# A change to a kernel

A Trainium2 kernel in raw Bass. Each change is traced through the code before it is run; then its result is given, and at the end why.

## The inputs

From the reference program:

~~~python
D_MODEL = 1024
BATCH = 1
SEQ = 512
DEPTH = 2
N_A_LAYERS = DEPTH // 2
N_B_LAYERS = DEPTH - N_A_LAYERS
HEAD_DIM = 64
SB_HEADS = D_MODEL // HEAD_DIM
NSA_HEADS = D_MODEL // HEAD_DIM
NSA_KV_GROUPS = 4
NSA_HPG = NSA_HEADS // NSA_KV_GROUPS
CMP_LEN = 32
CMP_STRIDE = 16
CMP_HIDDEN = 256
SEL_LEN = 64
SEL_TOPK = 16
WINDOW = 512
D_FF = 4 * D_MODEL
ROPE_THETA = 500000.0
ROT_DIM = HEAD_DIM // 4
Q_BLOCK = 128
NORM_EPS = 1e-5
NEG = -1e30
FORCED_SCORE = 1e6
DEPTH_2 = 1
MIX_WIDTH = D_MODEL
SWA_Q_HEADS = 8
SWA_KV_HEADS = 2
SWA_GROUP = SWA_Q_HEADS // SWA_KV_HEADS
WINDOW_2 = 128
BLOCK = 128
DIFF_HEADS = 4
DIFF_VDIM = 2 * HEAD_DIM
SWA_Q_COLS = SWA_Q_HEADS * HEAD_DIM
SWA_KV_COLS = SWA_KV_HEADS * HEAD_DIM
DIFF_QK_COLS = DIFF_HEADS * 2 * HEAD_DIM
DIFF_V_COLS = DIFF_HEADS * DIFF_VDIM
IN_COLS = SWA_Q_COLS + 2 * SWA_KV_COLS + 2 * DIFF_QK_COLS + DIFF_V_COLS
SWA_OUT = SWA_Q_HEADS * HEAD_DIM
DIFF_OUT = DIFF_HEADS * DIFF_VDIM
MEM_LEN = 256
CROSS_HEADS = 4
def setup_inputs(seed=0):
    out = dict(first_inputs(seed))
    for name, value in second_inputs(seed + 1).items():
        if name != "x":
            out[name + "_2"] = value
    return out
def setup_inputs(seed=0):
    import zlib
    import numpy as np
    out = dict(_drawn_inputs(seed))
    spreads = {}
    factors = {'kv_norm': 8.0,
     'nsa_gate_b': 4.53,
     'g_mix_2': 4.641,
     'sinks_2': 8.0,
     'lambda_q1_2': 6.379,
     'lambda_k1_2': 4.569,
     'lambda_k2_2': 4.039,
     'g_diff_2': 5.433,
     'g_cross_2': 8.0,
     'g_mem_2': 8.0,
     'g_mlp_2': 10.011,
     'g_final_2': 8.33}
    for name, (base, spread) in spreads.items():
        noise = np.random.default_rng([zlib.crc32(name.encode()), seed]).standard_normal(out[name].shape)
        drawn = base * np.exp(spread * noise) if base else spread * noise
        out[name] = __import__('jax').numpy.asarray(drawn.astype(out[name].dtype))
    for name, factor in factors.items():
        out[name] = (out[name] * factor).astype(out[name].dtype)
    return out
~~~

## The kernel

This version passes the check below. Parts that the changes do not touch are left out, as marked.

~~~python
import concourse.bass as bass
from concourse import mybir
from concourse.alu_op_type import AluOpType as ALU
from contextlib import ExitStack
import numpy as np
F32 = mybir.dt.float32
F32R = mybir.dt.float32r
I32 = mybir.dt.int32
ACT = mybir.ActivationFunctionType
AXL = mybir.AxisListType
P = 128
S = 512
D = 1024
KT = D // P
QT = S // P
MEM = 256
HD = 64
BLK = 256
CH = 4
NCMP = 31
# ... lines 21 to 23 left out
BIG = 3e38
# ... lines 25 to 35 left out
NBLK = 0
# ... lines 37 to 40 left out
def build_program(nc, dram, out):
    b = FIRST
    with ExitStack() as ctx:
        base = [(nc.sbuf_base + 63) // 64 * 64]
        def place(name, shape, dt=F32, at=None):
            size = 4 * int(np.prod(shape[1:]))
            size = (size + 31) // 32 * 32
            if at is None:
                at = base[0]
                base[0] += size
            return nc.alloc_sbuf_tensor_at(name, shape, dt, offset=at)
        def sem(name):
            return ctx.enter_context(nc.semaphore(name))
        KB = 1024
        x = place("x_res", [P, KT, S])
        HOFF = base[0]
        h_hi = place("h_hi", [P, KT, S], F32R)
        h_lo = place("h_lo", [P, KT, S], F32R)
        w_raw = place("w_raw", [P, 2, KT, BLK])
        w_hi = place("w_hi", [P, 2, KT, BLK], F32R)
        w_lo = place("w_lo", [P, 2, KT, BLK], F32R)
        OOFF = base[0]
        o_hi = place("o_hi", [P, KT, S], F32R)
        o_lo = place("o_lo", [P, KT, S], F32R)
        AOFF = base[0]
        base[0] += 48 * KB
        NOFF = base[0]
        nrm = place("nrm", [P, 2, S])
        rstd = place("rstd", [P, S])
        XOFF = base[0]
# ... lines 71 to 99 left out
        rcol = place("rcol", [P, QT])
        gain12 = place("gain12", [P, KT])
        hid_buf = place("hid_buf", [P, 2, S], at=NOFF)
        lamw = place("lamw", [P, 4, HD], at=AOFF + 32 * KB)
        lams = place("lams", [P, 8], at=AOFF + 34 * KB)
        lamp = place("lamp", [P, HD], at=AOFF + 35 * KB)
        assert base[0] <= nc.sbuf_usable_end, (base[0], nc.sbuf_usable_end)
        sb_qk = place("sb_qk", [P, 24, S], at=AOFF)
        left = place("left", [P, 3, 2, 5 * P], at=HOFF)
        leftT = place("leftT", [P, 2, 2, 5 * P], at=HOFF + 15 * KB)
        v_steps = place("v_steps", [P, 2, QT, P], at=HOFF + 25 * KB)
# ... lines 111 to 116 stand in the diff
        k_slc = place("k_slc", [P, 4, S], at=AOFF + 32 * KB)
        k_win = place("k_win", [P, 4, S], at=AOFF + 40 * KB)
        q_plain = place("q_plain", [P, KT, S], at=AOFF)
        q_rot = place("q_rot", [P, KT, S], at=AOFF + 16 * KB)
        n_probs = place("n_probs", [P, 4, 2, 5 * P], at=HOFF)
        n_probsT = place("n_probsT", [P, 2, 2, 5 * P], at=HOFF + 20 * KB)
        cmpT = place("cmpT", [P, 2, S], at=NOFF + KB)
        cstat = place("cstat", [P, 4, 16], at=NOFF)
        cpre, cwork, cexpb = (place("c" + n, [P, 2 * BLK], at=OOFF + 2 * i * KB) for i, n in enumerate(("pre", "work", "expb")))
        cact = place("cact", [P, 2, 4 * NCMP], at=OOFF + 6 * KB)
        cval = place("cval", [P, 2, 4, 4, NCP], at=OOFF + 16 * KB)
        gates_T = place("gates_T", [P, S], at=OOFF + 24 * KB)
        rope_t = place("rope_t", [P, 2, S], at=NOFF)
        angle = place("angle", [P, 2, S], at=OOFF + 8 * KB)
# ... lines 131 to 150 left out
        x_probsT = place("x_probsT", [P, 2, 2, S], at=AOFF + 40 * KB)
        macc = place("macc", [P, MEM], at=AOFF)
        msq = place("msq", [P, MEM], at=AOFF + 2 * KB)
        mrstd = place("mrstd", [P, MEM], at=AOFF + KB)
        ps = ctx.enter_context(nc.psum_tensor("ps", [P, 8, S], F32))
        flat = ps[:, :, :].rearrange("p a b -> p (a b)")
        raw_landed = [sem("raw_landed0"), sem("raw_landed1")]
        hi_ready, split_ready = sem("hi_ready"), sem("split_ready")
        tile_done, tile_free = sem("tile_done"), sem("tile_free")
        x_landed = [sem("x_landed%d" % i) for i in range(4)]
        first_landed, const_landed, mem_landed, pos_landed = sem("first_landed"), sem("const_landed"), sem("mem_landed"), sem("pos_landed")
        out_stored, shifted, dup_k, dup_a = sem("out_stored"), sem("shifted"), sem("dup_k"), sem("dup_a")
        sq_ready, acc_ready, sum_done = sem("sq_ready"), sem("acc_ready"), sem("sum_done")
        std_ready, rstd_ready, rhi_ready, r_ready = sem("std_ready"), sem("rstd_ready"), sem("rhi_ready"), sem("r_ready")
# ... lines 165 to 171 stand in the diff
            "s", "mx", "nm", "p", "rc", "pn", "t", "c0", "c1", "pv", "ohi", "olo"))
        n_s, n_mx, n_nm, n_p, n_rc, n_pn, n_pv, n_ohi, n_olo = (sem("n_" + n) for n in (
            "s", "mx", "nm", "p", "rc", "pn", "pv", "ohi", "olo"))
        n_t, n_c0, n_c1 = sem("n_t"), sem("n_c0"), sem("n_c1")
        b_added, b_hi, b_split, half_ready, cgel, cexp, ccmp, ccmp_done = (sem("c_" + n) for n in (
            "add", "bhi", "bsplit", "half", "gel", "exp", "cmp", "done"))
        cturned = sem("c_turned")
        rope_mm, rope_a, rope_b, rope_ready = sem("rope_mm"), sem("rope_a"), sem("rope_b"), sem("rope_ready")
        gsum, gexp, g_ready, lam_s, lam_e, consts_ready = sem("gsum"), sem("gexp"), sem("g_ready"), sem("lam_s"), sem("lam_e"), sem("consts_ready")
        trig_v, trig_a = sem("trig_v"), sem("trig_a")
        r_swapped, r_parts, r_turned = sem("r_swapped"), sem("r_parts"), sem("r_turned")
        f_s, f_mx, f_low, f_bias, f_snk, f_p, f_den, f_rc, f_scaled, f_a, f_t, f_c0, f_c1, f_pv, f_hi, f_lo = (sem("f_" + n) for n in (
            "s", "mx", "low", "bias", "snk", "p", "den", "rc", "scaled", "a", "t", "c0", "c1", "pv", "hi", "lo"))
        d_od, d_squared, d_summed, d_std, d_rstd, d_scaled, d_turned, d_hi, d_lo = (sem("d_" + n) for n in (
            "od", "squared", "summed", "std", "rstd", "scaled", "turned", "hi", "lo"))
        def wait(eng, s, value):
            if not isinstance(value, int) or value > 0:
                eng.wait_ge(s, value)
        def f32(ap):
            return ap.bitcast(F32)
# ... lines 192 to 198 left out
        NORMS = dict(
            mix0=norm(None, [x_split(g_of("mix0"))], [(x, S, None, acc)], "T"),
            mlp0=norm(b["sb_o"], [x_split(g_of("mlp0"))], [(x, S, None, acc)], "T"),
            kv=norm(b["kv"] - 4, [x_split(g_of("kv"))], [(x, S, None, acc)], "TN"),
            mlp1=norm(b["nsa_o"], [x_split(g_of("mlp1"))], [(x, S, None, acc)], "T"),
            mix2=norm(b["in"] - 4, [x_split(gain12)], [(x, S, None, acc), (x, S, g_of("final1"), acc2)], "double"),
            mem=norm(None, [], [], "memory"),
            cross=norm(b["out"], [x_split(g_of("cross"))], [(x, S, None, acc)], "T"),
            mlp2=norm(b["co"], [x_split(g_of("mlp2"))], [(x, S, None, acc)], "T"),
            final2=norm(NBLK - 4, [], [(x, S, None, acc)], "T"))
        counts = [0, 0, 0]
        for i, k in enumerate(NORMS.values()):
            k.update(i=i, h0=counts[0], s0=counts[1], a0=counts[2])
            counts[0] += KT * len(k["splits"])
# ... lines 213 to 222 stand in the diff
                act.activation(hi[:, t, 0:n], src[:, t, :], ACT.Copy, scale=g[:, t:t + 1]).then_inc(hhi_ready, 1)
            m = len(k["squares"])
            for p, (src, n, g, into) in enumerate(k["squares"] if squares else []):
                if t > 0:
                    wait(act, acc_ready, k["a0"] + m * (t - 1) + p)
                act.activation((into if t == 0 else sq)[:, 0:n], src[:, t, :], ACT.Square,
                               scale=1.0 if g is None else g[:, t:t + 1]).then_inc(sq_ready, 1)
        def vector_tile(dve, name, t, squares=True, splits=True):
            k = NORMS[name]
            m = len(k["splits"])
            for p, (src, n, g, hi, lo) in enumerate(k["splits"] if splits else []):
                dve.wait_ge(hhi_ready, k["h0"] + m * t + p + 1)
                dve.scalar_tensor_tensor(out=lo[:, t, 0:n], in0=src[:, t, :], scalar=g[:, t:t + 1], in1=f32(hi[:, t, 0:n]),
                                         op0=ALU.mult, op1=ALU.subtract).then_inc(h_ready, 1)
            m = len(k["squares"])
            for p, (src, n, g, into) in enumerate(k["squares"] if squares else []):
                dve.wait_ge(sq_ready, k["s0"] + m * t + p + 1)
                if t > 0:
                    wait(dve, acc_ready, k["a0"] + m * (t - 1) + p)
                    dve.tensor_tensor(into[:, 0:n], into[:, 0:n], sq[:, 0:n], ALU.add).then_inc(acc_ready, 1)
            if k["parts"] == "double" and t == KT - 1:
                dve.wait_ge(acc_ready, k["a1"] - 1)
                dve.scalar_tensor_tensor(out=acc2, in0=acc, scalar=EPS, in1=acc2, op0=ALU.mult, op1=ALU.add).then_inc(acc_ready, 1)
        def scalar_memory(act, first, n):
            for t in range(first, first + n):
                act.wait_ge(mem_landed, 16)
                act.activation(m_hi[:, t, :], mem[:, t, :], ACT.Copy, scale=g_of("mem")[:, t:t + 1]).then_inc(mem_hi, 1)
                wait(act, mem_added, t - 1)
                act.activation((macc if t == 0 else msq)[:, :], mem[:, t, :], ACT.Square).then_inc(mem_squared, 1)
        def vector_memory(dve, first, n):
            for t in range(first, first + n):
                dve.wait_ge(mem_hi, t + 1)
                dve.scalar_tensor_tensor(out=m_lo[:, t, :], in0=mem[:, t, :], scalar=g_of("mem")[:, t:t + 1], in1=f32(m_hi[:, t, :]),
                                         op0=ALU.mult, op1=ALU.subtract).then_inc(mem_split, 1)
                dve.wait_ge(mem_squared, t + 1)
                if t > 0:
                    wait(dve, mem_added, t - 1)
                    dve.tensor_tensor(macc[:, :], macc[:, :], msq[:, :], ALU.add).then_inc(mem_added, 1)
        MEMORY_TILES = {0: (0, 2), 1: (2, 3), 2: (5, 3)}
        def tensor_root(pe, name):
            k = NORMS[name]
            wait(pe, std_ready, k["i"])
            if k["parts"] == "memory":
                pe.wait_ge(mem_added, KT - 1)
                columns, tokens = macc, 2
            else:
                pe.wait_ge(acc_ready, k["a1"])
                mm = pe.matmul(ps[:, 4, :], ones[:, :], acc, start=True, stop=True)
                columns, tokens = acc, QT
# ... lines 272 to 280 left out
        def scalar_root(act, name):
            k = NORMS[name]
            if name == "mix0":
                for t in range(KT):
                    scalar_tile(act, name, t, splits=False)
            act.wait_ge(sum_done, k["i"] + 1)
            root = lambda dst, src, e=0: act.activation(dst, src, ACT.Sqrt, bias=eps_c[:, e:e + 1], scale=1.0 / D)
            if k["parts"] == "double":
                root(sq, ps[:, 4, :])
                root(rcol[:, :], ps[:, 6, 0:QT], 1)
                root(rstd[:, :], ps[:, 5, :], 1).then_inc(std_ready, 1)
                return
            if k["parts"] == "memory":
                root(mrstd[:, :], ps[:, 5, 0:MEM])
                root(rcol[:, 0:2], ps[:, 6, 0:2]).then_inc(std_ready, 1)
                return
            if k["parts"] == "TN":
                root(rcol[:, :], ps[:, 6, 0:QT])
            root(rstd[:, :], ps[:, 4, :]).then_inc(std_ready, 1)
        def vector_root(dve, name):
            k = NORMS[name]
            if name == "mix0":
                for t in range(KT):
                    vector_tile(dve, name, t, splits=False)
            dve.wait_ge(std_ready, k["i"] + 1)
            if k["parts"] != "T":
                n = 2 if k["parts"] == "memory" else QT
                dve.reciprocal(rcol[:, 0:n], rcol[:, 0:n])
            r = mrstd if k["parts"] == "memory" else rstd
            dve.reciprocal(r[:, :], r[:, :]).then_inc(rstd_ready, 1)
            dve.wait_ge(rstd_ready, k["i"] + 1)
# ... lines 312 to 318 left out
        def vector_place(dve, name, root, first=0, n=KT):
# ... lines 320 to 331 left out
        def block_steps(eng, n, step, ahead=0):
# ... lines 333 to 343 left out
        def scalar_split(act, blk, par, half):
            act.wait_ge(raw_landed[par], 16 * half + 16)
            wait(act, tile_done, 2 * blk - 2)
            act.activation(w_hi[:, par, :, :], w_raw[:, par, :, :], ACT.Copy).then_inc(hi_ready, 1)
        def vector_split(dve, blk, par):
            dve.wait_ge(hi_ready, blk + 1)
            dve.tensor_tensor(w_lo[:, par, :, :], w_raw[:, par, :, :], f32(w_hi[:, par, :, :]), ALU.subtract).then_inc(split_ready, 1)
# ... lines 351 to 358 left out
        def three(pe, o, l_hi, l_lo, r_hi, r_lo, first, last):
            pe.matmul(o, l_hi, r_hi, start=first, stop=False)
            pe.matmul(o, l_hi, r_lo, start=False, stop=False)
            return pe.matmul(o, l_lo, r_hi, start=False, stop=last)
        def tensor_block_T(pe, blk, par, r_hi, r_lo, n, ready=None, tiles=(0, 1), root=None, order=tuple(range(KT)), last=None, inner=None):
            pe.wait_ge(split_ready, blk + 1)
            for j in tiles:
                if inner is not None and j == 1:
                    inner(pe)
                pe.wait_ge(tile_free, 2 * blk + j + 1)
                for k in order:
                    if last is not None and j == 0 and k in last:
                        last[k]()
                    if ready is not None and j == 0:
                        wait(pe, *(ready(k) if callable(ready) else (ready[0], ready[1] + ready[2] * k + 1)))
                    w = slice(j * P, j * P + P)
                    mm = three(pe, ps[:, 2 * par + j, 0:n], w_hi[:, par, k, w], w_lo[:, par, k, w],
                               r_hi[:, k, 0:n], r_lo[:, k, 0:n], k == order[0], k == order[-1])
                mm.then_inc(tile_done, 1)
                if root is not None and j == (NORMS[root]["parts"] == "double"):
                    tensor_root(pe, root)
        def tensor_block_N(pe, blk, par, plan):
            a_hi, a_lo = (m_hi, m_lo) if plan is MEMORY else (h_hi, h_lo)
            pe.wait_ge(split_ready, blk + 1)
            for j, parts in plan:
                pe.wait_ge(tile_free, 2 * blk + j + 1)
# ... lines 385 to 389 left out
                mm.then_inc(tile_done, 1)
# ... lines 391 to 393 left out
        def ready(name, split=0):
            return (h_ready, NORMS[name]["h0"] + split, len(NORMS[name]["splits"]))
# ... lines 396 to 398 left out
        def tensor_linear_T(pe, first, n, r_hi, r_lo, tokens=S, ready=None, root=None, between=None, order=tuple(range(KT)), last=None):
            def step(i, u):
                head = isinstance(i, int) and i + u == 0
# ... lines 402 to 406 left out
        def tensor_linear_N(pe, first, n, plan, between=None):
# ... lines 408 to 411 left out
        def scalar_linear(act, first, n, root=None, between=None):
# ... lines 413 to 418 left out
        def vector_linear(dve, first, n, evacuate, root=None, between=None):
            def step(i, u):
# ... lines 421 to 423 left out
                for j in (0, 1):
                    dve.wait_ge(tile_done, 2 * (first + 2 * i + u) + j + 1)
                    evacuate(i, u, j, 2 * ((first + u) % 2) + j).then_inc(tile_free, 1)
# ... lines 427 to 436 left out
        def vector_residual(dve, name):
            first = NORMS[name]["first"]
            for q in range(4):
                next_split(dve, "vector", first, 0, q)
                for j in (0, 1):
                    t = 2 * q + j
                    dve.wait_ge(tile_done, 2 * first + t + 1)
                    dve.tensor_tensor(x[:, t, :], ps[:, 2 * ((first + q) % 2) + j, :], x[:, t, :], ALU.add).then_inc(tile_free, 1)
                    vector_tile(dve, name, t)
                if name == "cross" and q in MEMORY_TILES:
                    vector_memory(dve, *MEMORY_TILES[q])
        def to_T(dve, dst, n=S, root=rstd):
            return lambda i, u, j, bank: dve.tensor_tensor(dst[:, 4 * i + 2 * u + j, 0:n], ps[:, bank, 0:n], root[:, 0:n], ALU.mult)
        def to_N(dve, dst):
            def evacuate(i, u, j, bank):
                return dve.tensor_tensor(dst[:, 2 * j:2 * j + 2, span(BLK * (2 * i + u), BLK)],
# ... lines 453 to 522 stand in the diff
        BLOCKS = (((0, 0), (0, 3), (1, 3), (2, 3), (3, 3)), ((0, 1), (0, 2), (1, 1), (1, 2), (2, 2)))
        def segment(k, i):
            t = TILES[k % 2][i]
            at = P * (TILES[k % 2][0] + 1) if i else 0
            return t, at, P * (t + 1)
        EARLY = 2
        def left_of(k):
            return left_early[:, k, :, :] if k < EARLY else left[:, k % 3, :, :]
        def steps_of(p):
            return v_early if p == 0 else v_steps[:, p % 2, :, :]
        def score_bank(k):
            return 4 if k < EARLY else 0
        def tensor_sb(pe):
# ... lines 536 to 577 left out
            def first_scores(pe):
                pe.wait_ge(tile_free, 4 + 2 * (b["sb_qkv"] + 8))
                pe.wait_ge(k_begun, 1)
                scores(0)
            def rest():
# ... lines 583 to 585 left out
                pe.wait_ge(tile_free, 4 + 2 * b["sb_o"])
# ... lines 587 to 600 left out
        def scalar_sb(act):
            def beta(k):
                wait(act, k_t, k - 2)
                for i in (0, 1):
                    t, at, w = segment(k, i)
                    act.wait_ge(k_s, 2 * k + i + 1)
                    bank = score_bank(k) + 2 * i
                    act.activation(left_of(k)[:, :, at:at + w], ps[:, bank:bank + 2, 0:w], ACT.Sigmoid,
                                   scale=-HD ** -0.5).then_inc(k_left, 1)
            def copy(k):
                act.wait_ge(k_t, k + 1)
                wait(act, k_pv, k - 1)
                ins = act.activation(leftT[:, k % 2, :, :].rearrange("p a b -> p (a b)"), flat[:, 4 * S:4 * S + 10 * P],
                                     ACT.Copy, bias=-1.0)
                p = k // 2 + 1
                if p < PAIRS:
                    j = 2 * (k % 2)
                    ins = act.activation(v_steps[:, p % 2, j:j + 2, :].rearrange("p a b -> p (a b)"),
# ... lines 619 to 639 left out
        def vector_sb(dve):
# ... lines 641 to 645 left out
            def low(k):
# ... lines 647 to 671 left out
        SCORE_BANK, TURN_BANK = 4, 6
        VALUE_BANK = (0, 2, 2, 4)
# ... lines 674 to 719 left out
        def scalar_cross(act):
            def expo(h):
                act.wait_ge(c_nm, h + 1)
                wait(act, c_t, h - 1)
                for t in range(QT):
                    ins = act.activation(x_probs[:, h % 2, t, :], ps[:, SCORE_BANK + t // 2, MEM * (t % 2):MEM * (t % 2) + MEM], ACT.Exp,
                                         scale=MEM ** -0.5, bias=x_bias[:, h, t:t + 1], accum_out=x_sum[:, h, t:t + 1])
# ... lines 727 to 731 left out
            def high(h):
                act.wait_ge(c_pv, h + 1)
                for mt in range(2):
                    ins = act.activation(o_hi[:, 2 * h + mt, :], ps[:, VALUE_BANK[h] + mt, :], ACT.Copy)
# ... lines 736 to 750 left out
        def vector_cross(dve):
# ... lines 752 to 764 left out
            def low(h):
                dve.wait_ge(c_ohi, h + 1)
                for mt in range(2):
                    t = 2 * h + mt
                    ins = dve.tensor_tensor(o_lo[:, t, :], ps[:, VALUE_BANK[h] + mt, :], f32(o_hi[:, t, :]), ALU.subtract)
# ... lines 770 to 790 left out
        def pool_cross(pool):
            for h in range(HEADS):
                pool.wait_ge(c_rc, h + 1)
                for t in range(QT):
                    ins = pool.tensor_scalar(x_probs[:, h % 2, t, :], x_probs[:, h % 2, t, :], x_rcp[:, h, t:t + 1], None, ALU.mult)
                ins.then_inc(c_pn, 1)
        ND, NF = 8, 16
        def bank(n, i, e):
# ... lines 799 to 817 left out
        def tensor_mixed(pe):
            def scores(n):
                if n == ND:
                    pe.wait_ge(dup_a, 64)
                for i in (0, 1):
                    t, at, k0, w = part(n, i)
# ... lines 824 to 899 left out
        def scalar_mixed(act):
            def expo(n):
# ... lines 902 to 907 left out
                for i in (0, 1):
                    t, at, k0, w = part(n, i)
                    for e in (0, 1):
                        ins = act.activation(f_probs[:, n % 4, e, at:at + w], f_probs[:, n % 4, e, at:at + w], ACT.Exp, scale=-1.0,
# ... lines 912 to 942 left out
        def vector_mixed(dve):
            def largest(n):
                wait(dve, f_t, n - 3)
                for i in (0, 1):
                    t, at, k0, w = part(n, i)
# ... lines 948 to 950 left out
                    for e in (0, 1):
                        ins = dve.tensor_tensor_reduce(f_probs[:, n % 4, e, at:at + w], ps[:, bank(n, i, e), off:off + w], mask, -HD ** -0.5, BIG,
# ... lines 953 to 985 left out
            def output(n):
                if n % 2 == 0:
                    return
                if n < ND:
                    h = n // 2
                    dve.wait_ge(f_pv, n + 1)
                    dve.tensor_copy(od[:, h, :], ps[:, 6 + h % 2, :]).then_inc(d_od, 1)
                    if h == 3:
                        dve.wait_ge(d_od, 4)
                        for t in range(QT):
                            tile = od[:, h, P * t:P * t + P]
                            ins = dve.tensor_tensor_reduce(d_sq[:, P * t:P * t + P], tile, tile, 1.0, 0.0, ALU.mult, ALU.add,
                                                           d_sum[:, h, t:t + 1])
                        ins.then_inc(d_summed, 1)
                    return
                p = n // 2 - 4
                dve.wait_ge(f_hi, p + 1)
                dve.tensor_tensor(o_lo[:, p, :], ps[:, 6 + p % 2, :], f32(o_hi[:, p, :]), ALU.subtract).then_inc(f_lo, 1)
            def sums(h):
                dve.wait_ge(d_squared, h + 1)
                dve.tensor_reduce(d_sum[:, h, :], d_sq[:, :].rearrange("p (a b) -> p a b", a=QT), AXL.X,
                                  ALU.add).then_inc(d_summed, 1)
# ... lines 1008 to 1058 left out
        NSA = []
# ... lines 1060 to 1271 left out
        def scalar_swap(act, first, n):
            for k in range(first, first + n):
                act.wait_ge(tile_free, 4 + 2 * b["in"] + k + 1)
                wait(act, r_turned, k - 3)
                for to, at, sign in HALVES:
                    ins = act.activation(swapped[to:to + 32, k % 4, :], inp[at:at + 32, k, :], ACT.Copy, scale=sign)
# ... lines 1278 to 1286 left out
        def tensor_compress(pe):
            for c in range(2):
                for half in range(2):
                    blk = b["cmp"] + 2 * c + half
# ... lines 1291 to 1349 left out
        def vector_rows(c):
            def low(dve):
# ... lines 1352 to 1389 left out
        def vector_turned(dve):
# ... lines 1391 to 1393 left out
            for m in range(2):
                four = ps[:, 6, TC * (2 + m):TC * (3 + m)].rearrange("p (g n) -> p g n", g=4).unsqueeze(2).broadcast_to([P, 4, 4, NCMP])
                ins = dve.tensor_copy(cval[:, m, :, :, 0:NCMP], four)
# ... lines 1397 to 1452 left out
        def vector_gates(dve):
            gb = gate_b[:, :].unsqueeze(1).broadcast_to([P, QT, 48])
            blk = b["gate"]
# ... lines 1456 to 1509 left out
        def _(pe):
# ... lines 1511 to 1513 left out
            for q, behind, inner in ((8, None, None), (9, first_values, None), (10, first_scores, None), (11, None, second_scores)):
                blk = b["sb_qkv"] + q
# ... lines 1516 to 1537 left out
            gate, par = b["gate"], b["gate"] % 2
# ... lines 1539 to 1552 left out
            blk = b["in"] + 6
# ... lines 1554 to 1613 left out
        def _(dve):
            for _ in range(4):
                dve.engine_nop().then_inc(tile_free, 1)
# ... lines 1617 to 1627 left out
            for q in range(4):
                blk = b["sb_qkv"] + 8 + q
                next_split(dve, "vector", b["sb_qkv"] + 8, 0, q)
                for j in (0, 1):
                    if q == 3:
                        scan(j)
                    dve.wait_ge(tile_done, 2 * blk + j + 1)
                    value_tile(q // 2, q % 2, j, 2 * (blk % 2) + j).then_inc(tile_free, 1)
# ... lines 1636 to 1677 left out
            vector_linear(dve, b["ckv"], 4, to_T(dve, c_k, MEM, mrstd), root="mem",
                          between={1: lambda dve: vector_root(dve, "cross")})
            def memory_v(i, u, j, bank):
                return dve.tensor_scalar(c_v[:, j, span(BLK * (2 * i + u), BLK)], ps[:, bank, 0:BLK], rcol[:, j:j + 1], None, ALU.mult)
            vector_linear(dve, b["ckv"] + 4, 4, memory_v)
            vector_linear(dve, b["cq"], 4, to_T(dve, c_q), between=vector_cross(dve))
            vector_residual(dve, "mlp2")
            vector_mlp(dve, 2, "mlp2", "final2")
            vector_root(dve, "final2")
            vector_place(dve, "final2", rstd[:, :])
def weight_blocks(w):
# ... lines 1689 to 1698 stand in the diff
    m = np.zeros((P, P), np.float32)
    for p in range(P):
        d = p % period
        if d < half:
            m[p + half, p] = -1.0
        elif d < 2 * half:
            m[p - half, p] = 1.0
    return m
def constants():
    f = np.float32
    q, k = np.arange(P)[:, None], np.arange(P)[None, :]
# ... lines 1710 to 1772 left out
~~~

## The check

Each version is built for the chip and then run in the instruction-level simulator with its race detector on. The run must end, and the outputs must be finite and agree with the reference within bounds. A version can fail by a data race, a semaphore race, a deadlock, NaN or inf, wrong values, a read of memory that it has not written, or a refusal by the build. The simulator fills memory that was never written with NaN and refuses most reads of bytes that still belong to an earlier tile.

## Change 1, to the kernel above

~~~diff
--- before.py
+++ after.py
@@ -111,6 +111,13 @@
         v_tile = place("v_tile", [P, 2, S], at=NOFF)
         left_early = place("left_early", [P, 2, 2, 5 * P], at=OOFF + 16 * KB)
         v_early = place("v_early", [P, QT, P], at=OOFF + 26 * KB)
+        tok_raw = place("tok_raw", [P, 4, 4, BLK], at=AOFF)
+        tok_lo = place("tok_lo", [P, 4, 4, BLK], F32R, at=AOFF)
+        tok_hi = place("tok_hi", [P, 4, 4, BLK], F32R, at=AOFF + 16 * KB)
+        sum_raw = place("sum_raw", [P, 4, 4, P], at=AOFF + 32 * KB)
+        sum_lo = place("sum_lo", [P, 4, 4, P], F32R, at=AOFF + 32 * KB)
+        sum_hi = place("sum_hi", [P, 4, 4, P], F32R, at=AOFF + 40 * KB)
+        first_product = place("first_product", [P, BLK], at=XOFF)
         e_cmp = place("e_cmp", [P, 2, 4, S], at=AOFF)
         kv_nat = place("kv_nat", [P, 8, S], at=AOFF + 16 * KB)
         b_raw = place("b_raw", [P, 16, 4, NCMP], at=AOFF + 40 * KB)
@@ -165,7 +172,11 @@
         mem_hi, mem_split, mem_squared, mem_added, final1_ready = (sem(n) for n in (
             "mem_hi", "mem_split", "mem_squared", "mem_added", "final1_ready"))
         hhi_ready, h_ready, xn_ready = sem("hhi_ready"), sem("h_ready"), sem("xn_ready")
-        hid_y, hid_hi, hid_ready = sem("hid_y"), sem("hid_hi"), sem("hid_ready")
+        hid_y, hid_hi, hid_ready, hid_scaled = sem("hid_y"), sem("hid_hi"), sem("hid_ready"), sem("hid_scaled")
+        tok_made, tok_gained, tok_high, tok_ready = sem("tok_made"), sem("tok_gained"), sem("tok_high"), sem("tok_ready")
+        sums_made, sums_high, plain_high, plain_ready = sem("sums_made"), sem("sums_high"), sem("plain_high"), sem("plain_ready")
+        product_done, product_copied, product_added = sem("product_done"), sem("product_copied"), sem("product_added")
+        late_done, late_free = sem("late_done"), sem("late_free")
         k_mask, k_s, k_left, k_scan, k_v, k_first, k_begun, k_t, k_c, k_pv, k_hi, k_lo = (sem("k_" + n) for n in (
             "mask", "s", "left", "scan", "v", "first", "begun", "t", "c", "pv", "hi", "lo"))
         c_s, c_mx, c_nm, c_p, c_rc, c_pn, c_t, c_c0, c_c1, c_pv, c_ohi, c_olo = (sem("x_" + n) for n in (
@@ -213,10 +224,12 @@
             counts[1] += KT * len(k["squares"])
             counts[2] += max(0, KT - 1) * len(k["squares"]) + (k["parts"] == "double")
             k["a1"] = counts[2]
-        def scalar_tile(act, name, t, squares=True, splits=True):
+        def scalar_tile(act, name, t, squares=True, splits=True, final=None):
             k = NORMS[name]
             if name == "mix0":
                 act.wait_ge(x_landed[t // 2], 16)
+            elif final is not None:
+                act.wait_ge(*final)
             else:
                 act.wait_ge(tile_free, 4 + 2 * k["first"] + t + 1)
             for src, n, g, hi, lo in k["splits"] if splits else []:
@@ -453,70 +466,255 @@
                                          ps[:, bank, :].rearrange("p (a b) -> p a b", a=2),
                                          rcol[:, 2 * j:2 * j + 2].unsqueeze(2).broadcast_to([P, 2, BLK]), ALU.mult)
             return evacuate
-        def chunk_steps(eng, body):
-            body(0)
-            with eng.Fori(1, CH - 1) as c:
-                body(c)
-            body(CH - 1)
+        SLOTS = 32
+        PLAIN = 3
+        SEVENS = 16 - PLAIN
+        HIDDEN = {slot: slot for slot in range(PLAIN)}
+        HIDDEN.update({PLAIN + 1 + 2 * n: PLAIN + n for n in range(SEVENS)})
+        OUTPUT = {slot: v for v, slot in enumerate(slot for slot in range(SLOTS) if slot not in HIDDEN)}
+        LATE = 14
+        def seven(slot):
+            return slot in HIDDEN and HIDDEN[slot] >= PLAIN
+        def extra_bank(slot):
+            return 4 + 2 * (slot % 2)
+        def quarter(j, half, w):
+            return w[:, 4 * half:4 * half + 4, P * j:P * j + P]
+        def output_bank(blk, slot, i):
+            return 2 * (blk % 2) + i if i < 2 else extra_bank(slot) + i - 2
         def tensor_mlp(pe, m, name):
             first = b["mlp%d" % m]
-            def body(c):
-                start = isinstance(c, int) and c == 0
-                for q in range(4):
-                    head = start and q == 0
-                    tensor_block_T(pe, first + 8 * c + q, (first + q) % 2, h_hi, h_lo, S, ready(name) if head else None,
+            def product(bank, half, left, right):
+                at = BLK * half
+                for k in range(4):
+                    mm = three(pe, ps[:, bank, at:at + BLK], left[0][:, k, :], left[1][:, k, :], right[0][:, k, :], right[1][:, k, :],
+                               k == 0, k == 3)
+                return mm
+            def seven_products(slot):
+                blk = first + slot
+                par = blk % 2
+                n = SEVENS * m + HIDDEN[slot] - PLAIN
+                weights = lambda j, half: (quarter(j, half, w_hi[:, par, :, :]), quarter(j, half, w_lo[:, par, :, :]))
+                tokens = lambda half, side: (h_hi[:, 4 * half:4 * half + 4, BLK * side:BLK * side + BLK],
+                                             h_lo[:, 4 * half:4 * half + 4, BLK * side:BLK * side + BLK])
+                sums = lambda i: (sum_hi[:, i, :, :], sum_lo[:, i, :, :])
+                mixed = lambda i: (tok_hi[:, i, :, :], tok_lo[:, i, :, :])
+                low, c = 2 * par, extra_bank(slot)
+                pe.wait_ge(plain_ready, n + 1)
+                pe.wait_ge(tile_free, 2 * blk + 2)
+                product(c + 1, 0, weights(0, 0), tokens(0, 0)).then_inc(product_done, 1)
+                product(low, 0, weights(0, 1), tokens(1, 0))
+                pe.wait_ge(tok_ready, 2 * m + 2)
+                product(low + 1, 1, weights(1, 1), mixed(3))
+                pe.wait_ge(split_ready, blk + 1)
+                product(c, 0, sums(0), mixed(0))
+                product(c, 1, sums(1), mixed(1))
+                product(low, 1, sums(2), mixed(2))
+                product(low + 1, 0, sums(3), tokens(1, 1)).then_inc(tile_done, 2)
+            def output(slot):
+                blk, v = first + slot, OUTPUT[slot]
+                par, c = blk % 2, v // 2
+                w = lambda side, k, i: side[:, par, :, :].rearrange("p a b -> p (a b)")[:, S * k + P * i:S * k + P * i + P]
+                if v % 2 == 0:
+                    pe.wait_ge(hid_ready, 16 * m + 2 * c + 2)
+                pe.wait_ge(split_ready, blk + 1)
+                for i in range(4):
+                    if i % 2 == 0:
+                        pe.wait_ge(tile_free, 2 * blk + i // 2 + 1)
+                    for k in range(4):
+                        o = 4 * (c % 2) + k
+                        mm = three(pe, ps[:, output_bank(blk, slot, i), :], w(w_hi, k, i), w(w_lo, k, i), o_hi[:, o, :], o_lo[:, o, :],
+                                   k == 0, k == 3)
+                    if i % 2:
+                        mm.then_inc(tile_done, 1)
+                    elif v >= LATE:
+                        mm.then_inc(late_done, 1)
+            for slot in range(SLOTS):
+                if slot in OUTPUT:
+                    output(slot)
+                elif seven(slot):
+                    seven_products(slot)
+                else:
+                    head = slot == 0
+                    tensor_block_T(pe, first + slot, (first + slot) % 2, h_hi, h_lo, S, ready(name) if head else None,
                                    root=name if head else None)
-                for q in range(4, 8):
-                    tensor_block_T(pe, first + 8 * c + q, (first + q) % 2, o_hi, o_lo, S,
-                                   (hid_ready, 8 * (CH * m + c), 1) if q == 4 else None)
-            chunk_steps(pe, body)
         def scalar_mlp(act, m, name, following):
             first = b["mlp%d" % m]
-            def body(c):
-                for q in range(8):
-                    blk = first + 8 * c + q
-                    if not (isinstance(c, int) and blk + 1 >= NBLK):
-                        scalar_split(act, blk + 1, (first + q + 1) % 2, (first + q + 1) // 2 + 4 * c)
-                    if isinstance(c, int) and c + q == 0:
-                        scalar_root(act, name)
-                    for j in (0, 1):
-                        t = 2 * q + j
-                        n = 8 * (CH * m + c) + t
-                        if q < 4:
-                            act.wait_ge(tile_free, 2 * blk + j + 5)
-                            act.activation(hid_buf[:, t % 2, :], hid_buf[:, t % 2, :], ACT.Square).then_inc(hid_y, 1)
-                            act.wait_ge(hid_y, n + 1)
-                            act.activation(o_hi[:, t, :], hid_buf[:, t % 2, :], ACT.Copy).then_inc(hid_hi, 1)
-                        elif isinstance(c, int) and c == CH - 1:
-                            scalar_tile(act, following, t - 8)
-            chunk_steps(act, body)
+            def hidden(slot):
+                w, blk = HIDDEN[slot], first + slot
+                n = 16 * m + w
+                if seven(slot):
+                    act.wait_ge(hid_scaled, SEVENS * m + w - PLAIN + 1)
+                else:
+                    act.wait_ge(tile_free, 4 + 2 * blk + 2)
+                act.activation(hid_buf[:, :, :], hid_buf[:, :, :], ACT.Square).then_inc(hid_y, 1)
+                act.wait_ge(hid_y, n + 1)
+                t = 2 * w % 8
+                act.activation(o_hi[:, t:t + 2, :], hid_buf[:, :, :], ACT.Copy).then_inc(hid_hi, 1)
+            def plain_quarters(slot):
+                blk = first + slot
+                par = blk % 2
+                act.wait_ge(raw_landed[par], 16 * (blk // 2) + 16)
+                act.wait_ge(tile_done, 2 * blk - 2)
+                act.activation(w_hi[:, par, 4:8, :], w_raw[:, par, 4:8, :], ACT.Copy).then_inc(plain_high, 1)
+                act.activation(quarter(0, 0, w_hi[:, par, :, :]), quarter(0, 0, w_raw[:, par, :, :]), ACT.Copy).then_inc(plain_high, 1)
+            def sums(slot):
+                n = SEVENS * m + HIDDEN[slot] - PLAIN
+                act.wait_ge(sums_made, 4 * n + 3)
+                act.activation(sum_hi[:, 0:3, :, :], sum_raw[:, 0:3, :, :], ACT.Copy).then_inc(sums_high, 1)
+                act.wait_ge(sums_made, 4 * n + 4)
+                act.activation(sum_hi[:, 3, :, :], sum_raw[:, 3, :, :], ACT.Copy).then_inc(hi_ready, 1)
+            def copy_product(slot):
+                n = SEVENS * m + HIDDEN[slot] - PLAIN
+                act.wait_ge(product_done, n + 1)
+                act.activation(first_product[:, :], ps[:, extra_bank(slot) + 1, 0:BLK], ACT.Copy).then_inc(product_copied, 1)
+            def gained():
+                g = NORMS[name]["splits"][0][2]
+                act.wait_ge(tok_made, 4 * m + 1)
+                for k in range(4):
+                    ins = act.activation(tok_raw[:, 0, k, :], tok_raw[:, 0, k, :], ACT.Copy, scale=g[:, k:k + 1])
+                ins.then_inc(tok_gained, 1)
+            def tokens_high():
+                act.wait_ge(tok_made, 4 * m + 4)
+                for i in (0, 2):
+                    act.activation(tok_hi[:, i:i + 2, :, :], tok_raw[:, i:i + 2, :, :], ACT.Copy).then_inc(tok_high, 1)
+            for slot in range(SLOTS):
+                blk = first + slot
+                if seven(slot + 1):
+                    plain_quarters(slot + 1)
+                elif blk + 1 < NBLK:
+                    scalar_split(act, blk + 1, (blk + 1) % 2, (blk + 1) // 2)
+                if slot == 0:
+                    scalar_root(act, name)
+                if slot - 1 in HIDDEN:
+                    hidden(slot - 1)
+                if seven(slot + 1):
+                    sums(slot + 1)
+                if seven(slot):
+                    copy_product(slot)
+                if slot == 1:
+                    gained()
+                if slot == 2:
+                    tokens_high()
+                if OUTPUT.get(slot, 0) >= LATE:
+                    for i in range(4):
+                        final = (tile_free, 4 + 2 * blk + i // 2 + 1) if i % 2 else (
+                            late_free, 4 * m + 2 * (OUTPUT[slot] - LATE) + i // 2 + 1)
+                        scalar_tile(act, following, 4 * (OUTPUT[slot] % 2) + i, final=final)
         def vector_mlp(dve, m, name, following):
             first = b["mlp%d" % m]
-            def body(c):
-                for q in range(8):
-                    blk = first + 8 * c + q
-                    if not (isinstance(c, int) and blk + 1 >= NBLK):
-                        vector_split(dve, blk + 1, (first + q + 1) % 2)
-                    if isinstance(c, int) and c + q == 0:
-                        vector_root(dve, name)
-                    for j in (0, 1):
-                        bank = ps[:, 2 * ((first + q) % 2) + j, :]
-                        dve.wait_ge(tile_done, 2 * blk + j + 1)
-                        if q >= 4:
-                            t = 2 * (q - 4) + j
-                            dve.tensor_tensor(x[:, t, :], bank, x[:, t, :], ALU.add).then_inc(tile_free, 1)
-                            if isinstance(c, int) and c == CH - 1:
-                                vector_tile(dve, following, t)
-                            continue
-                        t = 2 * q + j
-                        n = 8 * (CH * m + c) + t
-                        if not (isinstance(c, int) and c == 0 and t < 2):
-                            dve.wait_ge(hid_ready, n - 1)
-                        dve.scalar_tensor_tensor(out=hid_buf[:, t % 2, :], in0=bank, scalar=0.0, in1=rstd[:, :],
-                                                 op0=ALU.max, op1=ALU.mult).then_inc(tile_free, 1)
-                        dve.wait_ge(hid_hi, n + 1)
-                        dve.tensor_tensor(o_lo[:, t, :], hid_buf[:, t % 2, :], f32(o_hi[:, t, :]), ALU.subtract).then_inc(hid_ready, 1)
-            chunk_steps(dve, body)
+            def sums_and_lows(slot):
+                blk = first + slot
+                par = blk % 2
+                n = SEVENS * m + HIDDEN[slot] - PLAIN
+                raw, hi, lo = (w[:, par, :, :] for w in (w_raw, w_hi, w_lo))
+                dve.wait_ge(raw_landed[par], 16 * (blk // 2) + 16)
+                dve.wait_ge(tile_done, 2 * blk - 2)
+                dve.tensor_tensor(sum_raw[:, 0, :, :], quarter(1, 0, raw), quarter(1, 1, raw), ALU.add).then_inc(sums_made, 1)
+                dve.tensor_tensor(sum_raw[:, 1, :, :], quarter(1, 0, raw), quarter(0, 0, raw), ALU.subtract).then_inc(sums_made, 1)
+                dve.wait_ge(sums_made, 4 * n + 1)
+                dve.tensor_tensor(sum_raw[:, 2, :, :], sum_raw[:, 0, :, :], quarter(0, 0, raw), ALU.subtract).then_inc(sums_made, 1)
+                dve.wait_ge(plain_high, 2 * n + 1)
+                dve.tensor_tensor(lo[:, 4:8, :], raw[:, 4:8, :], f32(hi[:, 4:8, :]), ALU.subtract)
+                dve.wait_ge(plain_high, 2 * n + 2)
+                dve.tensor_tensor(quarter(0, 0, lo), quarter(0, 0, raw), f32(quarter(0, 0, hi)), ALU.subtract).then_inc(plain_ready, 1)
+                dve.wait_ge(sums_made, 4 * n + 3)
+                dve.tensor_tensor(sum_raw[:, 3, :, :], quarter(0, 1, raw), sum_raw[:, 2, :, :], ALU.subtract).then_inc(sums_made, 1)
+                dve.wait_ge(sums_high, n + 1)
+                dve.wait_ge(sums_made, 4 * n + 4)
+                dve.tensor_tensor(sum_lo[:, 0:3, :, :], sum_raw[:, 0:3, :, :], f32(sum_hi[:, 0:3, :, :]), ALU.subtract)
+                dve.wait_ge(hi_ready, blk + 1)
+                dve.tensor_tensor(sum_lo[:, 3, :, :], sum_raw[:, 3, :, :], f32(sum_hi[:, 3, :, :]), ALU.subtract).then_inc(split_ready, 1)
+            def add_products(slot):
+                blk = first + slot
+                n = SEVENS * m + HIDDEN[slot] - PLAIN
+                low, c = 2 * (blk % 2), extra_bank(slot)
+                q = hid_buf[:, :, :].rearrange("p a (b c) -> p (a b) c", b=2)
+                two = lambda bank: ps[:, bank, :].rearrange("p (a b) -> p a b", a=2)
+                twice = lambda ap: ap.unsqueeze(1).broadcast_to([P, 2, BLK])
+                dve.wait_ge(hid_ready, 16 * m + HIDDEN[slot])
+                dve.wait_ge(product_copied, n + 1)
+                dve.wait_ge(tile_done, 2 * blk + 2)
+                dve.tensor_tensor(q[:, 0:2, :], two(low), twice(first_product[:, :]), ALU.add).then_inc(product_added, 1)
+                dve.wait_ge(product_added, 3 * n + 1)
+                dve.tensor_tensor(q[:, 2, :], ps[:, c, BLK:2 * BLK], q[:, 1, :], ALU.add).then_inc(product_added, 1)
+                dve.wait_ge(product_added, 3 * n + 2)
+                dve.tensor_tensor(q[:, 1:4:2, :], twice(ps[:, c, 0:BLK]), q[:, 1:3, :], ALU.add).then_inc(product_added, 1)
+                dve.wait_ge(product_added, 3 * n + 3)
+                dve.tensor_tensor(q[:, 1:3, :], two(low + 1), q[:, 1:3, :], ALU.add).then_inc(tile_free, 2)
+                dve.wait_ge(tile_free, 4 + 2 * blk + 2)
+                dve.scalar_tensor_tensor(out=hid_buf[:, :, :], in0=hid_buf[:, :, :], scalar=0.0,
+                                         in1=rstd[:, :].unsqueeze(1).broadcast_to([P, 2, S]),
+                                         op0=ALU.max, op1=ALU.mult).then_inc(hid_scaled, 1)
+            def plain_hidden(slot):
+                blk = first + slot
+                wait(dve, hid_ready, 16 * m + HIDDEN[slot])
+                for j in (0, 1):
+                    dve.wait_ge(tile_done, 2 * blk + j + 1)
+                    dve.scalar_tensor_tensor(out=hid_buf[:, j, :], in0=ps[:, 2 * (blk % 2) + j, :], scalar=0.0, in1=rstd[:, :],
+                                             op0=ALU.max, op1=ALU.mult).then_inc(tile_free, 1)
+            def hidden_low(slot):
+                w = HIDDEN[slot]
+                t = 2 * w % 8
+                dve.wait_ge(hid_hi, 16 * m + w + 1)
+                dve.tensor_tensor(o_lo[:, t:t + 2, :], hid_buf[:, :, :], f32(o_hi[:, t:t + 2, :]), ALU.subtract).then_inc(hid_ready, 1)
+            def output(slot):
+                blk, v = first + slot, OUTPUT[slot]
+                for i in (0, 2):
+                    t, bank = 4 * (v % 2) + i, output_bank(blk, slot, i)
+                    dve.wait_ge(tile_done, 2 * blk + i // 2 + 1)
+                    dve.tensor_tensor(x[:, t:t + 2, :], ps[:, bank:bank + 2, :], x[:, t:t + 2, :], ALU.add).then_inc(tile_free, 1)
+            def late_output(slot):
+                blk, v = first + slot, OUTPUT[slot]
+                for i in range(4):
+                    t, bank = 4 * (v % 2) + i, output_bank(blk, slot, i)
+                    if i % 2:
+                        dve.wait_ge(tile_done, 2 * blk + i // 2 + 1)
+                    else:
+                        dve.wait_ge(late_done, 4 * m + 2 * (v - LATE) + i // 2 + 1)
+                    dve.tensor_tensor(x[:, t, :], ps[:, bank, :], x[:, t, :], ALU.add).then_inc(tile_free if i % 2 else late_free, 1)
+                    vector_tile(dve, following, t)
+            g = NORMS[name]["splits"][0][2]
+            x_part = lambda k, side: x[:, k, BLK * side:BLK * side + BLK]
+            def token_difference():
+                dve.wait_ge(acc_ready, NORMS[name]["a1"])
+                dve.tensor_tensor(tok_raw[:, 0, :, :], x[:, 0:4, BLK:2 * BLK], x[:, 0:4, 0:BLK], ALU.subtract).then_inc(tok_made, 1)
+            def token_sums():
+                dve.wait_ge(tok_gained, m + 1)
+                for i, (k0, side, take) in ((2, (4, 1, 0)), (1, (0, 0, 2)), (3, (4, 0, 2))):
+                    if i == 1:
+                        dve.wait_ge(tok_made, 4 * m + 2)
+                    for k in range(4):
+                        ins = dve.scalar_tensor_tensor(out=tok_raw[:, i, k, :], in0=x_part(k0 + k, side), scalar=g[:, k0 + k:k0 + k + 1],
+                                                       in1=tok_raw[:, take, k, :], op0=ALU.mult, op1=ALU.subtract)
+                    ins.then_inc(tok_made, 1)
+            def tokens_low():
+                for n, i in enumerate((0, 2)):
+                    dve.wait_ge(tok_high, 2 * m + n + 1)
+                    dve.tensor_tensor(tok_lo[:, i:i + 2, :, :], tok_raw[:, i:i + 2, :, :], f32(tok_hi[:, i:i + 2, :, :]),
+                                      ALU.subtract).then_inc(tok_ready, 1)
+            for slot in range(SLOTS):
+                blk = first + slot
+                if seven(slot + 1):
+                    sums_and_lows(slot + 1)
+                elif blk + 1 < NBLK:
+                    vector_split(dve, blk + 1, (blk + 1) % 2)
+                if slot == 0:
+                    vector_root(dve, name)
+                    token_difference()
+                if slot == 1:
+                    token_sums()
+                if slot == 2:
+                    tokens_low()
+                if slot - 1 in HIDDEN:
+                    hidden_low(slot - 1)
+                if seven(slot):
+                    add_products(slot)
+                elif slot in HIDDEN:
+                    plain_hidden(slot)
+                elif OUTPUT[slot] < LATE:
+                    output(slot)
+                else:
+                    late_output(slot)
         PAIRS = 8
         STEPS = 2 * PAIRS
         TILES = ((3, 0), (2, 1))
@@ -1689,10 +1887,13 @@
     n = w.shape[1] // BLK
     return [np.ascontiguousarray(w[:, BLK * i:BLK * (i + 1)].reshape(KT, P, BLK).transpose(1, 0, 2)) for i in range(n)]
 def mlp_blocks(w1, w2):
-    out = []
-    for c in range(CH):
-        out += weight_blocks(w1[:, D * c:D * (c + 1)]) + weight_blocks(w2[D * c:D * (c + 1), :])
-    return out
+    hidden = weight_blocks(w1)
+    output = [np.ascontiguousarray(w2[S * c:S * c + S, S * half:S * half + S].reshape(4, P, S).transpose(1, 0, 2)).reshape(P, KT, BLK)
+              for c in range(8) for half in (0, 1)]
+    out = hidden[:3]
+    for n in range(13):
+        out += [output[n], hidden[3 + n]]
+    return out + output[13:]
 def features(a):
     return np.ascontiguousarray(a.T.reshape(-1, P, a.shape[0]).transpose(1, 0, 2))
 def rotation(period, half):
~~~

### Trace

1. Hunks in order.
 - Placements: tok_raw/tok_lo at AOFF (16 KiB), tok_hi at +16 KiB, sum_raw/sum_lo at +32 KiB (8 KiB), sum_hi at +40 KiB, first_product at XOFF (1 KiB).
 - Semaphores: hid_scaled, tok_*, sums_*, plain_*, product_*, late_*.
 - scalar_tile gains `final`.
 - chunk_steps and the three mlp bodies become 32 unrolled slots: 3 plain hidden blocks, 13 seven-product blocks, 16 output blocks; banks 0-3 by block parity, 4-7 by slot.
 - mlp_blocks reorders the weights.

2. Space: tok ends at 32 KiB, sums at 48 KiB, exactly the AOFF reservation. Nothing grows the base.

3. Slot tables. HIDDEN is 0, 1, 2, 4, 6, ..., 28. OUTPUT is 3, 5, ..., 29, then 30 and 31, so v = 0..13, 14, 15. mlp_blocks emits hidden[:3], then output[n], hidden[3+n] for 13 n, giving slot 27 = output 12 and slot 28 = hidden 15, then outputs 13-15. They agree. An output block is flattened [P,4,512], read at `S * k + P * i`; output row tile is 4*(v%2)+i, hidden chunk v//2. Consistent.

4. Is the algebra right? With A(j,half), B(half,side): sums are S1=A21+A22, A21-A11, S2=S1-A11, S4=A12-S2. Tokens: T1=B12-B11; index 2 is B22-T1=T2; index 1 is B11-T2=B12-B22; index 3 is B21-T2. Products: bank c+1 A11B11; low A12B21 | S2T2; c S1T1 | (A21-A11)(B12-B22); low+1 S4B22 | A22(B21-T2). In add_products: q0=C11, q1=U2; q2=U2+P7=U3; q1,q3 = P5+U2, P5+U3; then q1+=S4B22, q2+=A22(B21-T2). These are C12, C21, C22 of Winograd's form. The gain is applied to T1 by `gained`, and to x_part by the scalar operand with the right k0. Values hold.

5. `q[:, 1:4:2, :]` written from `q[:, 1:3, :]`: index 1 onto itself, 2 read into 3. Nothing is read after being overwritten. Each add has one PSUM operand and one SBUF operand, which respects the PSUM page's limit of one PSUM tensor input per VectorE instruction.

6. Two groups in one bank with start=True: `product(low, 0, ...)` ends at k==3 before `product(low, 1, ...)` begins; the same holds for c and low+1. The Trainium skill's PSUM page says first_mm clears bits and not data, so the first half survives.

7. Semaphore counts, first seven slot (slot 4, m=0, n=0). ACT trip 3: plain_high 1, 2; sums waits sums_made 3, then 4; hi_ready is raised once, as scalar_split does. DVE: sums_made 1, 2, 3, 4, plain_ready 1, split_ready once. PE raises tile_done by 2 and DVE tile_free by 2, so per-block totals keep two. The overview speaks of compute semaphores incremented by 1; does an increment of 2 get refused? The printed lines show no such check. This remains a small doubt.

8. Deadlock, trip 3: ACT runs plain_quarters(4), hidden(2), sums(4). DVE runs sums_and_lows(4), which waits sums_high; ACT reaches it after hidden(2), needing tile_free of slot 2 from DVE trip 2. No cycle. Trip 4: DVE vector_split(5) needs scalar_split(5), needing slot 3 done on PE, which needs hid_ready 2 from DVE trips 1 and 2. add_products(4) needs hid_ready 3, from trip 3. Trip 1: ACT hidden(0) then gained; DVE token_sums waits tok_gained, and hidden(0) needs only DVE trip 0. Trip 2 has the same shape. Trip 29: hidden_low(28) gives hid_ready 16 before slot 30 needs it. Trip 30: late_done, late_free, hhi_ready, h_ready and acc_ready form a forward chain; the tile_free waits of PE slot 30 ask only for slot 28's frees.

9. Bank reuse. Slot 3, i=1 writes bank low+1 with only `tile_free, 2 * blk + 1` waited, which is slot 1's j=0. Could DVE still be reading slot 1's j=1 bank? The output waits `hid_ready, 16 * m + 2 * c + 2` = 2 first, raised by hidden_low(1) after both plain_hidden reads. Ordered. From slot 5 on, the earlier output frees both low banks with its first increment. Slot 30 follows seven slot 28, freed by 2 at once. The next linear's first block needs slot 30's first tile_free, after i=1, so both low banks are read.

10. Banks 4, 5 at slot 4 follow the root's reads, which precede plain_hidden(0). copy_product reads bank 5 after product_done while PE writes low, low+1 and c: other banks. Slot 6 overwrites bank 5 only after slot 4's tile_free, which follows product_copied.

11. o_hi reuse: w=4 (slot 6) overwrites tiles 0, 1, read by outputs v=0, 1 in slots 3 and 5. ACT hidden(6) waits hid_scaled, after slot 6's tile_done. MATMULs complete in program order (TensorE page), so the earlier reads are over. In general v=w-3 sits at slot 2w-3, before 2w-2.

12. In-place buffers. tok_lo over tok_raw: tokens_low waits tok_high 2m+n+1, raised per pair after ACT's read. sum_lo 0:3 waits sums_high and also `sums_made, 4 * n + 4`, since sum 3 reads sum 2. sum_lo 3 waits hi_ready. The next sums (slot 6) wait `tile_done, 2 * blk - 2`, i.e. slots through 4. first_product's rewrite is ordered through slot 4's tile_free.

13. x read-after-write on DVE: slot 3 to slot 7 is separated by `dve.wait_ge(tile_free, 4 + 2 * blk + 2)` in add_products. Slot 29 to slot 31 runs through PE's tile_free waits and then late_done/tile_done. token_sums reads x in trip 1, before output(3). ACT reads x in scalar_tile after late_free (4m+1..4) or tile_free (+1, +2), matching the DVE increments.

14. h_hi is overwritten for the following norm at slot 30, after late_free; its last reads are in slot 28. Fine.

15. hid_buf: plain_hidden and add_products wait hid_ready for every earlier block; ACT squares after tile_free or hid_scaled and copies after hid_y. Closed.

16. AOFF and XOFF now carry mlp data. The attention data there is spent: token_difference waits acc_ready of the norm, after the residual. Whether some DMA prefetch targets AOFF during an mlp (mem, b_raw), what else lies at XOFF, and whether chunk_steps has another user stand in lines left out.

17. Weighing: no count, bank or order fails in the printed lines. The riskiest new access is slot 3's write of bank low+1, closed by the hid_ready wait. Residual doubt rests on unseen users of AOFF and XOFF and on the increment of 2. The forecast is that the version passes.

Verdict before the run: it passes the check (chance of passing: 82 in 100).

### Result

The version passed the check. It also gave the right result on a Trainium2 chip.

## Why change 1 passed

A near version failed with a data race:

~~~text
PsumBankConflict: PSUM bank conflict (core 0): PE WRITE(ps) and the earlier Activation READ(ps) both use PSUM bank 4, partitions 0-31, and nothing orders them: the earlier instruction is Activation instruction #147 and engine PE is only synchronized with Activation instructions through #145.
Prior Instruction I-12729 : ACT Activation wait:S[product_done]>=1 out=[dt.float32@first_product_112_set:[[256, 128], [1, 256]]] in=[dt.float32@ps_set+2048:[[4096, 128], [1, 256]], 0, 1, 0] func=ActivationFunctionType.Copy  update:S[product_copied]++1
[cut]
~~~

From that version to this one:

~~~diff
--- before.py
+++ after.py
@@ -502,11 +502,11 @@
                 pe.wait_ge(plain_ready, n + 1)
                 pe.wait_ge(tile_free, 2 * blk + 2)
-                product(c, 0, weights(0, 0), tokens(0, 0)).then_inc(product_done, 1)
+                product(c + 1, 0, weights(0, 0), tokens(0, 0)).then_inc(product_done, 1)
                 product(low, 0, weights(0, 1), tokens(1, 0))
                 pe.wait_ge(tok_ready, 2 * m + 2)
                 product(low + 1, 1, weights(1, 1), mixed(3))
                 pe.wait_ge(split_ready, blk + 1)
-                product(c, 1, sums(0), mixed(0))
-                product(c + 1, 0, sums(1), mixed(1))
+                product(c, 0, sums(0), mixed(0))
+                product(c, 1, sums(1), mixed(1))
                 product(low, 1, sums(2), mixed(2))
                 product(low + 1, 0, sums(3), tokens(1, 1)).then_inc(tile_done, 2)
@@ -567,5 +567,5 @@
                 n = SEVENS * m + HIDDEN[slot] - PLAIN
                 act.wait_ge(product_done, n + 1)
-                act.activation(first_product[:, :], ps[:, extra_bank(slot), 0:BLK], ACT.Copy).then_inc(product_copied, 1)
+                act.activation(first_product[:, :], ps[:, extra_bank(slot) + 1, 0:BLK], ACT.Copy).then_inc(product_copied, 1)
             def gained():
                 g = NORMS[name]["splits"][0][2]
@@ -637,7 +637,7 @@
                 dve.tensor_tensor(q[:, 0:2, :], two(low), twice(first_product[:, :]), ALU.add).then_inc(product_added, 1)
                 dve.wait_ge(product_added, 3 * n + 1)
-                dve.tensor_tensor(q[:, 2, :], ps[:, c + 1, 0:BLK], q[:, 1, :], ALU.add).then_inc(product_added, 1)
+                dve.tensor_tensor(q[:, 2, :], ps[:, c, BLK:2 * BLK], q[:, 1, :], ALU.add).then_inc(product_added, 1)
                 dve.wait_ge(product_added, 3 * n + 2)
-                dve.tensor_tensor(q[:, 1:4:2, :], twice(ps[:, c, BLK:2 * BLK]), q[:, 1:3, :], ALU.add).then_inc(product_added, 1)
+                dve.tensor_tensor(q[:, 1:4:2, :], twice(ps[:, c, 0:BLK]), q[:, 1:3, :], ALU.add).then_inc(product_added, 1)
                 dve.wait_ge(product_added, 3 * n + 3)
                 dve.tensor_tensor(q[:, 1:3, :], two(low + 1), q[:, 1:3, :], ALU.add).then_inc(tile_free, 2)
~~~

The place most likely to break is ScalarE's early copy of the first product while TensorE is still running the other six. `product(c + 1, 0, weights(0, 0), tokens(0, 0))` raises product_done, and `copy_product` reads `ps[:, extra_bank(slot) + 1, 0:BLK]`. Nothing makes TensorE wait for that copy inside the slot, so no later product of the slot may use that bank. In the passing version the rest write low, low+1 and c only; bank c+1 is written next by an output with the same slot parity or by slot + 2's seven products, after frees that follow VectorE's `product_copied` wait.

The near version put the first product in c, columns 0:BLK, and then ran `product(c, 1, sums(0), mixed(0))` into the other half of that bank. Its message names this pair: PE's write to bank 4, and the Activation read waiting `S[product_done]>=1` with input `ps_set+2048`; 2048 elements are 4 × 512, so bank 4, c at slot 4. The columns are disjoint, but the PSUM page's rule is per bank × quadrant, not per address, and on trn2 it measured TensorE writes against ScalarE reads at disjoint columns raising a collision. The rule comes from the skill page and the message. The passing version ran correctly on the chip.

The trace in hindsight. The forecast was right. Step 10 decided it: the copy's bank is apart from "low, low+1 and c", and its reuse follows product_copied. Step 9 holds too: the outputs in slots 5 to 31 of odd number follow outputs in slots 3 to 29, all with OUTPUT below LATE, whose first add reads both low banks; slot 30 follows seven slot 28, and the step's next-linear sentence covers slot 30's split frees. The run settles step 7's doubt about increments of 2. Step 16 rested on left-out lines about AOFF, XOFF and chunk_steps; the pass settles that no conflict was met there.

To carry over. When a change lets ScalarE or VectorE read one PSUM result before TensorE finishes the rest of a block, check that no unordered later matmul writes that same bank, even in other columns.
